# A change to a kernel

A Trainium2 kernel in raw Bass. Each change is traced through the code before it is run; then its result is given, and at the end why.

## The inputs

From the reference program:

~~~python
D_MODEL = 1024
BATCH = 1
SEQ = 256
DEPTH = 1
DEC_BATCH = 8
DEC_SEQ = 1
PAST_LEN = 2048
PAGE_SIZE = 128
D_MIX = D_MODEL
CONV_CH = D_MIX // 2
CONV_WIDTH = 31
GDN_HEADS = 4
GDN_DK = 128
GDN_DV = 128
GDN_QK = GDN_HEADS * GDN_DK
GDN_V = GDN_HEADS * GDN_DV
QKV_CH = 2 * GDN_QK + GDN_V
SHORT_CONV = 4
GDN_CHUNK = 64
N_MEM = 256
X_HEADS = 4
X_HEAD_DIM = D_MODEL // X_HEADS
N_EXPERTS = 32
TOP_K = 4
D_EXPERT = D_MODEL
SWIGLU_LIMIT = 7.0
SWIGLU_ALPHA = 1.702
NORM_EPS = 1e-6
OFF_QKV = 2 * CONV_CH
OFF_Z = OFF_QKV + QKV_CH
OFF_A = OFF_Z + GDN_V
OFF_B = OFF_A + GDN_HEADS
P_IN = OFF_B + GDN_HEADS
kernel_name = 'hymba_conformer_gdn_moe_step'
~~~

The reference program's inputs, by name, type and shape:

~~~text
x_prompt: float32 [1, 256, 1024]
mem_prompt: float32 [1, 256, 1024]
x_sample: float32 [8, 1, 1024]
state_conformer_conv: float32 [1, 8, 30, 512]
state_gdn_conv: float32 [1, 8, 3, 1536]
state_gdn: float32 [1, 8, 4, 128, 128]
cache_mem_k: float32 [1, 8, 256, 4, 256]
cache_mem_v: float32 [1, 8, 256, 4, 256]
w_in: float32 [1, 1024, 3080]
b_glu: float32 [1, 1024]
w_dw: float32 [1, 31, 512]
b_dw: float32 [1, 512]
ln_g: float32 [1, 512]
ln_b: float32 [1, 512]
w_sc: float32 [1, 4, 1536]
a_log: float32 [1, 4]
dt_bias: float32 [1, 4]
g_onorm: float32 [1, 128]
w_out: float32 [1, 1024, 1024]
g_mix: float32 [1, 1024]
g_xattn: float32 [1, 1024]
g_mem: float32 [1, 1024]
w_xq: float32 [1, 1024, 1024]
w_mk: float32 [1, 1024, 1024]
w_mv: float32 [1, 1024, 1024]
w_xo: float32 [1, 1024, 1024]
g_moe: float32 [1, 1024]
w_router: float32 [1, 1024, 32]
b_router: float32 [1, 32]
w_gu: float32 [1, 32, 1024, 2048]
b_gu: float32 [1, 32, 2048]
w_dn: float32 [1, 32, 1024, 1024]
b_dn: float32 [1, 32, 1024]
g_final: float32 [1024]
~~~

## The kernel

This version passes the check below. Parts that the changes do not touch are left out, as marked.

~~~python
import math
from contextlib import ExitStack
import concourse.bass as bass
from concourse import mybir
ALU = mybir.AluOpType
ACT = mybir.ActivationFunctionType
AX = mybir.AxisListType
F32 = mybir.dt.float32
I32 = mybir.dt.int32
U32 = mybir.dt.uint32
P = 128
def pre_moe_jobs(levels, sample_groups):
    jobs = [("gmix",)] + [("xn_t", c) for c in range(8)]
    jobs += [("qkv", 0), ("param", 0), ("param", 1), ("short_hist",), ("ab",), ("qkv", 1), ("ab_t",), ("x_t", 0)]
    for f in range(2, 4):
        jobs += [("qkv", f), ("x_t", f - 1)]
# ... lines 17 to 55 stand in the diff
    return jobs
def bass_hymba_step(nc, a, outs):
# ... lines 58 to 60 left out
    (y_prompt, y_sample, o_conf_p, o_short_p, o_gdn_p, o_mem_k, o_mem_v, o_conf_s, o_short_s, o_gdn_s) = outs
    TP = x_prompt.shape[1]
    TS = x_sample.shape[0]
    T = TP + TS
    D = x_prompt.shape[2]
    KT = D // P
    NT = TP // P
    H = st_gdn.shape[2]
    BH = TS * H
    E = w_gu.shape[1]
    TAPS = w_dw.shape[1]
    HC = TAPS - 1
    SC = w_sc.shape[1]
    HS = SC - 1
    QF = w_sc.shape[2] // P
    CF = w_dw.shape[2] // P
    NMEM = mem_prompt.shape[1]
    XH = cache_k.shape[3]
    XD = cache_k.shape[4]
    LEVELS = 7
# ... lines 81 to 85 left out
    NG = BH // GROUP
    ROWS = [(0, 0, P), (1, P, P), (2, TP, TS)]
    with ExitStack() as ctx:
# ... lines 89 to 92 left out
        def sem(name):
            if name not in sems:
                sems[name] = ctx.enter_context(nc.semaphore(name))
            return sems[name]
        bank = [ctx.enter_context(nc.psum_tensor(f"bank{i}", [P, 512], F32)) for i in range(8)]
        JOB = {key: n for n, key in enumerate(pre_moe_jobs(LEVELS, NG))}
# ... lines 99 to 102 left out
        def ps(key):
            return bank[job(key) % 8]
# ... lines 105 to 115 left out
        def drained(ins, key):
            ins.then_inc(sem(f"drained{job(key) % 8}"), 1)
        def wait_filled(eng, *key):
            eng.wait_ge(sem(f"filled{job(key) % 8}"), uses(key))
        def wait_drained(eng, *key):
            eng.wait_ge(sem(f"drained{job(key) % 8}"), uses(key))
        ring = sb("ring", [P, 12, 2048])
        region_m = sb("region_m", [P, 8192])
        region_p = sb("region_p", [P, 10560])
        scratch = ring[:, 8:12, :].rearrange("p s n -> p (s n)")
        def carve(base, at, n, dims=None, **sizes):
            v = base[:, at:at + n]
            return v.rearrange(dims, **sizes) if dims else v
# ... lines 129 to 135 left out
        hT = sb("hT", [P, KT, T])
        mix = sb("mix", [P, KT, T])
        rn = sb("rn", [P, 2, T])
# ... lines 139 to 146 left out
        inv_len = carve(region_m, 0, 2 * H * T, "p (f t) -> p f t", f=2 * H)
# ... lines 148 to 150 left out
        qkv = carve(region_p, 3204, QF * T, "p (f t) -> p f t", f=QF)
# ... lines 152 to 161 left out
        decay, beta_row, neg_l, inv_x, inv_t = (tiles(scratch, 1024 * i) for i in range(5))
        k_bg, v_beta, k_dec, inv_u, intra, q_g = (tiles(region_m, 1024 * i) for i in range(6))
        v_new = tiles(region_m, 6144)
# ... lines 165 to 179 stand in the diff
        probs = carve(region_p, 4224, 2048, "p (t h m) -> p t h m", t=NT, h=XH)
# ... lines 181 to 195 stand in the diff
        s_pT = mix[:, 6:8, :].rearrange("p a b -> p (a b)")[:, 0:2 * TS * BH].rearrange("p (m b c) -> p m b c", m=2, b=TS)
        x2_sq = carve(region_p, 2112, KT * T)
# ... lines 198 to 226 left out
        q_scratch = nc.dram_tensor("q_scratch", (TS, D), F32, kind="Internal").ap()
# ... lines 228 to 235 left out
        def pcol(name, i):
            return par[:, 0, PR[name] + i:PR[name] + i + 1]
# ... lines 238 to 249 left out
        ge = small[:, 120:144]
        bg = small[:, 144:152]
        s_rhs = small[:, 160:224]
        s_eg = small[:, 224:256]
        s_beta = small[:, 256:288]
        s_kq = small[:, 288:320]
        s_r = small[:, 320:352]
        s_v = small[:, 352:384]
# ... lines 258 to 261 left out
        smx = small[:, 440:444]
# ... lines 263 to 272 left out
        def cols(w, c0):
# ... lines 274 to 283 stand in the diff
        block = ctx.enter_context(nc.Block())
# ... lines 285 to 298 left out
        def _(sp):
            sp.dma_start(x_tok[:, 0, :], x_prompt[0, 0:P, :]).then_inc(sem("x0_in"), 16)
            sp.dma_start(x_tok[0:TS, 2, :], x_sample[:, 0, :]).then_inc(sem("xs_in"), 16)
# ... lines 302 to 314 stand in the diff
                    j = i - NKV
                    if j < TS:
                        sp.wait_ge(sem("k_used"), j + 1)
# ... lines 318 to 323 left out
            for g, (_, w, c0) in enumerate(GROUPS):
# ... lines 325 to 327 left out
                if g == 1:
# ... lines 329 to 331 left out
                        param(PR[name], n, w1[0].rearrange("(c p) -> c p", p=P))
# ... lines 333 to 347 stand in the diff
                if n < 4:
                    wait_filled(sp, *LAST[12 + n])
# ... lines 350 to 355 left out
                    sp.wait_ge(sem("mv_out"), 16)
# ... lines 357 to 369 left out
        def _(pool):
# ... lines 371 to 408 left out
            for j in range(3):
                wait_drained(pool, "tail_g", j)
                c0 = j * 512
# ... lines 412 to 414 left out
            wait_drained(pool, "tail_c")
            pool.dma_start(o_conf_p[0, 0], tail_rows[0:HC, :]).then_inc(sem("tails_out"), 16)
# ... lines 417 to 430 stand in the diff
            for b in range(TS):
                if b >= 4:
# ... lines 433 to 438 stand in the diff
            pool.dma_start(bias_sb[0:E, :], b_gu[0, :, 0:D]).then_inc(sem("biases_in"), 16)
            pool.dma_start(bias_sb[E:2 * E, :], b_gu[0, :, D:2 * D]).then_inc(sem("biases_in"), 16)
# ... lines 441 to 450 left out
        def _(pe):
            def project(key, g, f, src, width, ready=None):
                open_bank(pe, key)
                pe.wait_ge(sem(f"group{g % 4}"), 16 * (g // 4 + 1))
                w = wslot(g)
                for k in range(KT):
                    if ready is not None:
                        ready(k)
                    m = pe.matmul(ps(key)[:, 0:width], w[:, k, f * P:(f + 1) * P], src[:, k, 0:width],
                                  start=(k == 0), stop=(k == KT - 1))
                filled(m, key)
# ... lines 462 to 497 left out
            for key in sorted(JOB, key=JOB.get):
# ... lines 499 to 660 left out
                    pe.wait_ge(sem("s_kq"), 1)
                    filled(pe.matmul(ps(key)[:, 0:BH], ones[:, :], s_kq[:, :], start=True, stop=True), key)
                elif kind in ("s_krow", "s_vrow"):
                    open_bank(pe, key)
                    pe.wait_ge(sem("k_pad" if kind == "s_krow" else "v_pad"), 1)
                    src = k_pad if kind == "s_krow" else v_pad
                    filled(pe.transpose(ps(key)[:, 0:P], src.rearrange("p j r -> p (j r)"), ident[:, :]), key)
# ... lines 668 to 679 stand in the diff
                    open_bank(pe, key)
# ... lines 681 to 696 left out
                elif kind == "mem_t":
                    open_bank(pe, key)
                    if key[1] == 0:
                        pe.wait_ge(sem("mem_in"), 16)
                    for t in range(2):
                        ins = pe.transpose(ps(key)[:, t * P:(t + 1) * P], mem_tok[:, t, key[1] * P:(key[1] + 1) * P],
# ... lines 703 to 709 stand in the diff
                    for k in range(KT):
                        wait_drained(pe, "mem_t", k)
# ... lines 712 to 729 left out
                elif kind == "conv_hist":
                    open_bank(pe, key)
                    pe.wait_ge(sem("conv_rows_in"), 16)
                    for u in range(2):
                        f = 2 * key[1] + u
                        for a2 in range(2):
                            c0 = (2 * u + a2) * 120
                            ins = pe.transpose(ps(key)[:, c0:c0 + 120], conv_rows[0:120, a2, f * P:(f + 1) * P],
                                               ident[0:120, 0:120])
                    filled(ins, key)
# ... lines 740 to 745 stand in the diff
                elif kind == "tail_c":
# ... lines 747 to 759 left out
                elif kind == "w_out":
# ... lines 761 to 781 stand in the diff
                    open_bank(pe, key)
                    for j in range(4):
                        wait_drained(pe, "mk_t", j)
# ... lines 785 to 820 left out
                    pe.wait_ge(sem("s_probs"), 1)
# ... lines 822 to 988 left out
        def _(act):
# ... lines 990 to 997 left out
            def link(ins):
                chain[0] += 1
                ins.then_inc(sem("act_step"), 1)
                act.wait_ge(sem("act_step"), chain[0])
            def ln_exp_table():
                act.preload_act_table_set("natural_log_exp_and_others")
# ... lines 1004 to 1035 left out
            def softplus_parts():
# ... lines 1037 to 1041 left out
                link(act.activation(ealog, alog, ACT.Exp))
                act.activation(eb, ab[:, :, 4:8], ACT.Exp, scale=-1.0).then_inc(sem("softplus"), 1)
# ... lines 1044 to 1049 stand in the diff
                if f == 1:
                    softplus_parts()
# ... lines 1052 to 1057 stand in the diff
                        drained(act.copy(conv_hist[:, 2 * j:2 * j + 2].rearrange("p f b j -> p (f b j)"),
# ... lines 1059 to 1061 left out
            def z_copy(i):
# ... lines 1063 to 1068 stand in the diff
                act.activation(mix_sq[:, f, :], qkv[:, f, :], ACT.Square).then_inc(sem("qk_sq"), 1)
            ln_exp_table()
            act.wait_ge(sem("gs"), 1)
            act.activation(ge, gs, ACT.Exp).then_inc(sem("ge"), 1)
# ... lines 1073 to 1089 left out
                    sem("inv_len"), 1)
# ... lines 1091 to 1093 left out
            def glu_gate(i):
                wait_filled(act, "glu_b", i)
                if i >= 2:
                    wait_drained(act, "glu_a", i - 2)
# ... lines 1098 to 1104 stand in the diff
                    drained(act.copy(inv_x[c].rearrange("p h n -> p (h n)"), ps(key)[:, :]), key)
                elif key[0] == "glu_b":
# ... lines 1107 to 1136 stand in the diff
                                    ACT.Square, accum_out=m_ss[:, t:t + 1]))
# ... lines 1138 to 1142 left out
                drained(act.mul(mk_tok[:, t, hf * 512:(hf + 1) * 512], ps(("mk", j))[:, :], m_rs[:, t:t + 1]),
                        ("mk", j))
# ... lines 1145 to 1150 left out
                drained(act.activation(mix[:, h, :], ps(("o_norm", h))[:, 0:T], ACT.Ln, bias=eps_t[:, 0:1],
                                       scale=1.0 / P), ("o_norm", h))
            for h in range(H):
                wait_drained(act, "o_norm", h)
            act.activation(mix[:, 0:H, :], mix[:, 0:H, :], ACT.Exp, scale=-0.5).then_inc(sem("o_inv_root"), 1)
            def mv_copy(j):
                hf, t = divmod(j, 2)
# ... lines 1158 to 1172 stand in the diff
            act.wait_ge(sem("ln_scaled"), 1)
            for f in range(CF):
# ... lines 1175 to 1181 stand in the diff
            wait_filled(act, "q_s")
            for h in range(XH):
# ... lines 1184 to 1196 stand in the diff
                    for u in range(2):
                        h = 2 * hp + u
                        ins = act.activation(probs[:, t, h, :], ps(("score", t, hp))[:, u * NMEM:(u + 1) * NMEM],
# ... lines 1200 to 1205 stand in the diff
                    drained(act.copy(pT[:, 2 * hp:2 * hp + 2, :, t * P:(t + 1) * P],
# ... lines 1207 to 1209 left out
            drained(act.copy(s_attn_rows, ps(("s_attn", 0))[:, :]), ("s_attn", 0))
# ... lines 1211 to 1285 left out
        def _(dve):
            chain = [0]
            def link(ins):
                chain[0] += 1
                ins.then_inc(sem("dve_step"), 1)
                dve.wait_ge(sem("dve_step"), chain[0])
# ... lines 1292 to 1363 left out
                            ins.then_inc(sem("qkv_conv"), 1)
# ... lines 1365 to 1393 left out
            drained(dve.tensor_copy(gs[:, 0:16], ps(("decay_small",))[:, 0:16]), ("decay_small",))
# ... lines 1395 to 1402 left out
            dve.wait_ge(sem("ge"), 1)
# ... lines 1404 to 1409 left out
                dve.wait_ge(sem("inv_len"), n)
# ... lines 1411 to 1416 left out
            def by_head(key):
                return ps(key)[:, :].rearrange("p (h n) -> p h n", h=H)
# ... lines 1419 to 1432 left out
            def conv_some(n):
                for f, j in conv_steps[:n]:
                    dve.wait_ge(sem("dve_step"), conv_mark[f])
                    src = glu[:, f, j:j + TP]
                    sample = conv[:, f, TP:T]
                    if j == 0:
                        wait_drained(dve, "glu_a", f)
                        ins = dve.tensor_scalar(conv[:, f, 0:TP], src, dw(0, f), pcol("b_dw", f), ALU.mult, ALU.add)
                    elif j < TAPS:
                        ins = dve.scalar_tensor_tensor(out=conv[:, f, 0:TP], in0=src, scalar=dw(j, f),
                                                       in1=conv[:, f, 0:TP], op0=ALU.mult, op1=ALU.add)
                    elif j == TAPS:
                        wait_drained(dve, "conv_hist", f // 2)
                        w = par[:, 1, 0:DW_ROWS].rearrange("p (j f) -> p f j", f=CF)[:, f, 0:HC]
                        ins = dve.tensor_tensor(conv_hist[:, f], conv_hist[:, f],
                                                w.unsqueeze(1).to_broadcast([P, TS, HC]), ALU.mult)
                    elif j == TAPS + 1:
                        ins = dve.tensor_reduce(sample, conv_hist[:, f], AX.X, ALU.add)
                    elif j == TAPS + 2:
                        ins = dve.scalar_tensor_tensor(out=sample, in0=glu[:, f, HC + TP:HC + T], scalar=dw(HC, f),
                                                       in1=sample, op0=ALU.mult, op1=ALU.add)
                    else:
                        dve.tensor_scalar(sample, sample, pcol("b_dw", f), None, ALU.add).then_inc(
                            sem("conv_done"), 1)
                        continue
                    chain[0] += 1
                    ins.then_inc(sem("dve_step"), 1)
                    conv_mark[f] = chain[0]
                del conv_steps[:n]
            order = sorted(JOB, key=JOB.get)
            for key in order[JOB[("inv_t", 0, 0)]:JOB[("w_neg",)]]:
                if key == ("inv_x", 1, 0):
                    unit_vectors(2, range(H))
                    dve.wait_ge(sem("unit"), 2 * H)
                elif key == ("inv_x", 2, 0):
                    dve.tensor_tensor(s_kq.rearrange("p (b h) -> p h b", b=TS), qkv[:, 0:H, TP:T],
# ... lines 1469 to 1474 stand in the diff
                                              qkv[:, H:2 * H, TP + 4 * m:TP + 4 * m + 4].rearrange("p h j -> p j h"))
# ... lines 1476 to 1486 left out
                elif key[0] == "qk":
                    wait_filled(dve, *key)
                    drained(dve.tensor_tensor(intra[key[1]], by_head(key), decay[key[1]], ALU.mult), key)
                elif key[0] == "inv_t":
                    lv, c = key[1:]
# ... lines 1492 to 1505 stand in the diff
                    wait_drained(dve, "glu_b", i)
# ... lines 1507 to 1533 stand in the diff
                    "p (j h) -> p j h", j=4))
            ins.then_inc(sem("v_pad"), 1)
            dve.tensor_tensor(s_kq, s_kq, s_v, ALU.mult).then_inc(sem("s_vn"), 1)
            link(dve.tensor_tensor(s_o, rd[:, :, 0], s_eg, ALU.mult))
# ... lines 1538 to 1554 stand in the diff
            dve.wait_ge(sem("o_inv_root"), 1)
# ... lines 1556 to 1560 left out
                ins = dve.scalar_tensor_tensor(out=conv[:, f, :], in0=ps(("ln_mean",))[:, 0:T],
                                               scalar=-1.0 / (CF * P), in1=conv[:, f, :], op0=ALU.mult, op1=ALU.add)
# ... lines 1563 to 1577 left out
            for b in range(TS):
                dve.wait_ge(sem(f"kv{b % NKV}"), 16 * (b // NKV + 1))
                dve.wait_ge(sem(f"q_bc{b % 4}"), 16 * (b // 4 + 1))
                for m in range(2):
                    for h in range(XH):
                        kb = kv[b % NKV][:, m, h * XD:(h + 1) * XD]
# ... lines 1584 to 1597 stand in the diff
                    c = 4 * t + 2 * hp
# ... lines 1599 to 1603 left out
            for t in range(2):
                for hp in range(2):
                    wait_drained(dve, "score", t, hp)
                    c = 4 * t + 2 * hp
                    link(dve.reciprocal(srec[:, c:c + 2], ssum[:, c:c + 2]))
# ... lines 1609 to 1614 stand in the diff
                for b in range(TS):
# ... lines 1616 to 1634 stand in the diff
            dve.memset(hg, 0.0).then_inc(sem("hg_ready"), 1)
# ... lines 1636 to 1776 left out
~~~

## The check

Each version is built for the chip and then run in the instruction-level simulator with its race detector on. The run must end, and the outputs must be finite and agree with the reference within bounds. A version can fail by a data race, a semaphore race, a deadlock, NaN or inf, wrong values, a read of memory that it has not written, or a refusal by the build. The simulator fills memory that was never written with NaN and refuses most reads of bytes that still belong to an earlier tile.

## Change 1, to the kernel above

~~~diff
--- before.py
+++ after.py
@@ -17,39 +17,37 @@
     jobs += [("conv_hist", j) for j in range(2)]
     for f in range(4, 9):
         jobs += [("qkv", f), ("x_t", f - 1)]
-    jobs += [("qkv", f) for f in range(9, 12)]
-    jobs += [("z", 0), ("decay_small",)]
+        if f == 6:
+            jobs += [("tail_g", 0)]
+    jobs += [("qkv", 9), ("qkv", 10), ("tail_g", 1), ("qkv", 11)]
+    jobs += [("z", 0), ("tail_g", 2), ("decay_small",)]
     jobs += [("decay_row", 0), ("decay_row", 1), ("beta_row", 0), ("beta_row", 1)]
     jobs += [("l2", f) for f in (4, 5, 6, 7, 0, 1, 2, 3)] + [("z", 1), ("kk", 0), ("kk", 1), ("z", 2)]
     jobs += [("inv_t", 0, 0), ("inv_t", 0, 1)]
-    fill = [[(n, i)] for i in range(4) for n in ("glu_b", "glu_a")]
-    fill += [[("v_tok", 0), ("v_tok", 1), ("k_tok", 0), ("k_tok", 1)], [("qk", 0), ("qk", 1)], [("z", 3)]]
+    turned = [[], [("v_tok", 0), ("v_tok", 1)], [("qk", 0), ("qk", 1)], [("k_tok", 0)], [("k_tok", 1)], [], []]
+    solved = [[]] + [[("glu_b", i)] for i in range(4)] + [[("z", 3)], [("s_read", 0), ("s_read", 1)]]
+    merged = [[]] + [[("glu_a", i)] for i in range(4)] + [[("tail_c",), ("s_krow",), ("s_decay",), ("s_kq",)]]
     for lv in range(1, levels):
-        jobs += [("inv_x", lv, 0), ("inv_x", lv, 1)]
-        jobs += fill.pop(0)
-        jobs += [("inv_d", lv, 0), ("inv_d", lv, 1)]
+        jobs += turned[lv] + [("inv_x", lv, 0), ("inv_x", lv, 1)]
+        jobs += solved[lv] + [("inv_d", lv, 0), ("inv_d", lv, 1)]
         if lv < levels - 1:
-            jobs += fill.pop(0)
-            jobs += [("inv_t", lv, 0), ("inv_t", lv, 1)]
-    for f in fill:
-        jobs += f
-    jobs += [("w_neg",), ("v_new", 0), ("state", 0), ("v_new", 1), ("o_t", 0), ("o_t", 1), ("state", 1)]
-    jobs += [("tail_g", j) for j in range(3)] + [("tail_c",)]
-    jobs += [("s_decay",), ("s_kq",), ("s_krow",), ("s_read", 0), ("s_read", 1)] + [("mem_t", c) for c in range(8)]
-    jobs += [("s_rd",), ("mk", 0), ("s_vrow",), ("mk", 1)]
+            jobs += merged[lv] + [("inv_t", lv, 0), ("inv_t", lv, 1)]
+    jobs += [("s_rd",), ("w_neg",), ("v_new", 0), ("mem_t", 0), ("mem_t", 1), ("state", 0), ("o_t", 0), ("s_vrow",)]
+    jobs += [("mem_t", 2), ("mem_t", 3), ("v_new", 1), ("mem_t", 4), ("mem_t", 5), ("state", 1), ("o_t", 1)]
+    jobs += [("mem_t", 6), ("mem_t", 7), ("mk", 0)]
     jobs += [("s_outer", g) for g in range(sample_groups)]
-    jobs += [("mk", 2), ("mk", 3)]
-    jobs += [("o_norm", h) for h in range(4)]
-    jobs += [("mv", 0), ("mv", 1)] + [("mk_t", j) for j in range(4)]
-    jobs += [("ln_mean",), ("mv", 2), ("ln_var",), ("mv", 3)]
+    jobs += [("mk", 1), ("mk", 2), ("mk", 3)]
+    jobs += [("o_norm", h) for h in range(4)] + [("mk_t", j) for j in range(4)]
+    jobs += [("ln_mean",), ("mv", 0), ("ln_var",), ("mv", 1)]
     jobs += [("w_out", d) for d in range(8)]
-    jobs += [("q_s",), ("x_norm",)] + [("xq", d) for d in range(8)] + [("s_score_t",)]
+    jobs += [("q_s",), ("x_norm",)] + [("xq", d) for d in range(8)]
     for t in range(2):
         jobs += [("score", t, 0), ("score", t, 1)]
+    jobs += [("mv", 2), ("s_score_t",), ("mv", 3)]
     for t in range(2):
         jobs += [("prob_t", t, 0), ("prob_t", t, 1)]
-        jobs += [("s_prob_t",)] if t == 0 else [("s_attn", 0)]
-    jobs += [("attn", d) for d in range(8)] + [("s_attn", 1), ("s_attn_t",)]
+    jobs += [("s_prob_t",)] + [("attn", d) for d in range(4)] + [("s_attn", 0), ("attn", 4), ("attn", 5)]
+    jobs += [("s_attn", 1), ("attn", 6), ("attn", 7), ("s_attn_t",)]
     jobs += [("xo", d) for d in range(8)]
     jobs += [("logits",), ("moe_norm",), ("h_tok", 0), ("h_tok", 1), ("logits_t",)] + [("h_tok", i) for i in range(2, 6)]
     jobs += [("position",)]
@@ -165,15 +163,15 @@
         w_neg = carve(region_m, 7168, 512, "p (h n) -> p h n", h=H)
         state = carve(region_m, 7680, 512, "p (h n) -> p h n", h=H)
         state_out = carve(scratch, 5120, 512, "p (h n) -> p h n", h=H)
-        s_state = carve(scratch, 0, BH * P, "p (c n) -> p c n", c=BH)
+        s_state = [carve(base, 0, BH * P // 2, "p (c n) -> p c n", c=BH // 2) for base in (region_p, scratch)]
         conv_rows = carve(scratch, 5632, 1024, "p (a n) -> p a n", a=2)
         conv_hist = carve(scratch, 6656, CF * TS * HC, "p (f b j) -> p f b j", f=CF, b=TS)
         tail_rows = carve(scratch, 7616, 512)
         tail_g_rows = [conv_rows[0:HS + TS, 0, :], conv_rows[0:HS + TS, 1, :], tail_rows[64:64 + HS + TS, :]]
         memT = carve(region_m, 0, KT * NMEM, "p (c t) -> p c t", c=KT)
         mkT = carve(region_m, 2048, KT * NMEM, "p (c t) -> p c t", c=KT)
-        mem_tok = carve(region_m, 4096, 2 * D, "p (t d) -> p t d", t=2)
-        mk_tok = mem_tok
+        mem_tok = carve(region_p, 3204, 2 * D, "p (t d) -> p t d", t=2)
+        mk_tok = carve(region_m, 4096, 2 * D, "p (t d) -> p t d", t=2)
         mv_tok = carve(region_m, 6144, 2 * D, "p (t d) -> p t d", t=2)
         qT = carve(region_p, 0, KT * T, "p (c t) -> p c t", c=KT)
         oT = carve(region_p, 2112, KT * T, "p (c t) -> p c t", c=KT)
@@ -181,15 +179,16 @@
         pT = carve(region_p, 6272, 2048, "p (h u t) -> p h u t", h=XH, u=2)
         q_bc = carve(region_p, 6272, 4096, "p (s n) -> p s n", s=4)
         kv = [v.rearrange("p (t d) -> p t d", t=2)
-              for v in [ring[:, 8 + i, :] for i in range(4)] + [region_m[:, 0:2048], region_m[:, 4096:6144]]]
+              for v in [ring[:, 8 + i, :] for i in range(4)] + [region_m[:, 4096:6144]]]
         NKV = len(kv)
         s_sc = sb("s_sc", [P, 2, BH])
         k_pad = rn[:, 0, 0:P].rearrange("p (j r) -> p j r", j=4)
         v_pad = rn[:, 0, P:2 * P].rearrange("p (j r) -> p j r", j=4)
         k_row = rn[:, 1, 0:P]
         qk_s = rn[:, 1, P:P + 64].rearrange("p (m f j) -> p m f j", m=2, f=2 * H)
-        s_prod = [carve(region_p, 512 * m, 512) for m in range(2)]
-        v_blocks = carve(region_p, 1024, 8 * P, "p (r n) -> p r n", r=8)
+        v_s = rn[:, 1, P + 64:P + 64 + BH]
+        s_prod = [carve(region_p, 2112 + 512 * m, 512) for m in range(2)]
+        v_blocks = carve(region_p, 5252, 8 * P, "p (r n) -> p r n", r=8)
         s_pr = mix[0:BH, 0, 0:NMEM]
         q_s = mix[0:TS, 2:6, :].rearrange("p a b -> p (a b)")[:, 0:D]
         s_attn_rows = mix[:, 2:4, :].rearrange("p a b -> p (a b)")[:, 0:512]
@@ -274,10 +273,10 @@
             return w[0, :, c0:c0 + 512].rearrange("(k p) n -> p k n", p=P)
         GROUPS = [("qkv", w_in, 1024), ("qkv", w_in, 1536), ("qkv", w_in, 2048), ("z", w_in, 2560),
                   ("glu_b", w_in, 512), ("glu_a", w_in, 0), ("mk", w_mk, 0), ("mk", w_mk, 512),
-                  ("mv", w_mv, 0), ("mv", w_mv, 512), ("w_out", w_out, 0), ("w_out", w_out, 512),
-                  ("xq", w_xq, 0), ("xq", w_xq, 512), ("xo", w_xo, 0), ("xo", w_xo, 512)]
+                  ("mv", w_mv, 0), ("w_out", w_out, 0), ("w_out", w_out, 512), ("xq", w_xq, 0), ("xq", w_xq, 512),
+                  ("mv", w_mv, 512), ("xo", w_xo, 0), ("xo", w_xo, 512)]
         LAST = [("qkv", 3), ("qkv", 7), ("qkv", 11), ("z", 3), ("glu_b", 3), ("glu_a", 3), ("mk", 1), ("mk", 3),
-                ("mv", 1), ("mv", 3), ("w_out", 3), ("w_out", 7), ("xq", 3), ("xq", 7), ("xo", 3), ("xo", 7)]
+                ("mv", 1), ("w_out", 3), ("w_out", 7), ("xq", 3), ("xq", 7), ("mv", 3), ("xo", 3), ("xo", 7)]
         def wslot(g):
             return ring[:, 2 * (g % 4):2 * (g % 4) + 2, :].rearrange("p s n -> p (s n)").rearrange(
                 "p (k n) -> p k n", k=KT)
@@ -302,13 +301,11 @@
             sp.dma_start(x_tok[:, 1, :], x_prompt[0, P:2 * P, :]).then_inc(sem("x1_in"), 16)
             def load_kv(i):
                 if i == 0:
-                    sp.wait_ge(sem("s_state_out"), 16)
+                    sp.wait_ge(sem("s_state_out"), 32)
                     sp.wait_ge(sem("tails_out"), 16 * 8)
                     sp.wait_ge(sem("conv_done"), CF)
                     sp.wait_ge(sem("state_p_out"), 16)
                 if i == 4:
-                    wait_filled(sp, "mv", 3)
-                if i == 5:
                     wait_filled(sp, "mk_t", 3)
                     sp.wait_ge(sem("mk_out"), 16)
                 if i >= NKV:
@@ -333,15 +330,20 @@
                     param(PR["w_sc"], SC * QF, w_sc[0].rearrange("j (f p) -> (j f) p", p=P))
                     sp.dma_start(rows[0:DW_ROWS, 1, :], w_dw[0].rearrange("j (f p) -> (j f) p", p=P)).then_inc(
                         sem("param_in"), 16)
+                if g == 7:
+                    for j in range(3):
+                        wait_filled(sp, "tail_g", j)
+                    sp.wait_ge(sem("qkv_conv"), QF)
+                    half = st_gdn[0].rearrange("(m b) h k v -> m k (b h) v", m=2)
+                    sp.dma_start(s_state[0], half[0]).then_inc(sem("s_state_in"), 16)
+                    for c in range(NT):
+                        wait_drained(sp, "qk", c)
+                    sp.dma_start(s_state[1], half[1]).then_inc(sem("s_state_in"), 16)
+                    wait_drained(sp, "k_tok", 1)
+                    sp.dma_start(mem_tok, mem_prompt[0].rearrange("(t p) d -> p t d", p=P)).then_inc(sem("mem_in"), 16)
                 if g >= 4:
                     wait_filled(sp, *LAST[g - 4])
                 sp.dma_start(wslot(g), cols(w, c0)).then_inc(sem(f"group{g % 4}"), 16)
-                if g == 8:
-                    wait_drained(sp, "inv_d", LEVELS - 1, 1)
-                    sp.dma_start(s_state, st_gdn[0].rearrange("b h k v -> k (b h) v")).then_inc(sem("s_state_in"), 16)
-                    wait_drained(sp, "state", 1)
-                    wait_drained(sp, "o_t", 1)
-                    sp.dma_start(mem_tok, mem_prompt[0].rearrange("(t p) d -> p t d", p=P)).then_inc(sem("mem_in"), 16)
             for i in range(NKV, 2 * TS):
                 load_kv(i)
             for n in (0, 1, 4, 5, 6, 7, 2, 3):
@@ -417,14 +419,13 @@
             pool.dma_start(o_conf_s[0, :, HC - 1, :], tail_rows[HC:HC + TS, :]).then_inc(sem("tails_out"), 16)
             for g in range(NG):
                 wait_drained(pool, "s_outer", g)
-            pool.dma_start(o_gdn_s[0].rearrange("b h k v -> k (b h) v"), s_state).then_inc(sem("s_state_out"), 16)
+            half = o_gdn_s[0].rearrange("(m b) h k v -> m k (b h) v", m=2)
+            for m in range(2):
+                pool.dma_start(half[m], s_state[m]).then_inc(sem("s_state_out"), 16)
             for t in range(2):
                 for hf in range(2):
                     wait_drained(pool, "mk", 2 * hf + t)
             pool.dma_start(o_mem_k[0, 0].rearrange("(t p) h d -> p t (h d)", p=P), mk_tok).then_inc(sem("mk_out"), 16)
-            for t in range(4):
-                wait_drained(pool, "mv", t)
-            pool.dma_start(o_mem_v[0, 0].rearrange("(t p) h d -> p t (h d)", p=P), mv_tok).then_inc(sem("mv_out"), 16)
             wait_drained(pool, "q_s")
             pool.dma_start(q_scratch, q_s).then_inc(sem("q_scratch"), 16)
             pool.wait_ge(sem("q_scratch"), 16)
@@ -433,6 +434,9 @@
                     pool.wait_ge(sem("k_used"), b - 3)
                 pool.dma_start(q_bc[:, b % 4, :], q_scratch[b:b + 1, :].to_broadcast([P, D])).then_inc(
                     sem(f"q_bc{b % 4}"), 16)
+            for t in range(4):
+                wait_drained(pool, "mv", t)
+            pool.dma_start(o_mem_v[0, 0].rearrange("(t p) h d -> p t (h d)", p=P), mv_tok).then_inc(sem("mv_out"), 16)
             for d in range(8):
                 wait_drained(pool, "attn", d)
             wait_filled(pool, "s_attn", 1)
@@ -668,12 +672,12 @@
                 elif kind == "s_read":
                     m = key[1]
                     open_bank(pe, key)
-                    pe.wait_ge(sem("s_state_in"), 16)
+                    pe.wait_ge(sem("s_state_in"), 32)
                     pe.wait_ge(sem("k_pad"), 1)
                     for j in range(4):
                         b = 4 * m + j
                         ins = pe.matmul(ps(key)[32 * j:32 * j + 32, :], qk_s[:, m, :, :].rearrange("p f j -> p (f j)"),
-                                        s_state[:, b * H:(b + 1) * H, :].rearrange("p c n -> p (c n)"), start=True,
+                                        s_state[m][:, j * H:(j + 1) * H, :].rearrange("p c n -> p (c n)"), start=True,
                                         stop=True)
                     filled(ins, key)
                 elif kind == "s_rd":
@@ -703,7 +707,7 @@
                                            ident[:, :])
                     filled(ins, key)
                 elif kind in ("mk", "mv"):
-                    g = (6 if kind == "mk" else 8) + key[1] // 2
+                    g = (6, 7)[key[1] // 2] if kind == "mk" else (8, 13)[key[1] // 2]
                     t = key[1] % 2
                     open_bank(pe, key)
                     pe.wait_ge(sem(f"group{g % 4}"), 16 * (g // 4 + 1))
@@ -740,6 +744,7 @@
                 elif kind == "tail_g":
                     open_bank(pe, key)
                     for u in range(4):
+                        wait_drained(pe, "qkv", 4 * key[1] + u)
                         ins = pe.transpose(ps(key)[0:HS + TS, u * P:(u + 1) * P],
                                            u_raw[:, 4 * key[1] + u, TP:TP + HS + TS], ident[:, :])
                     filled(ins, key)
@@ -761,21 +766,21 @@
                     if key[1] == 0:
                         pe.wait_ge(sem("mix_conv"), CF)
                         pe.wait_ge(sem("mix_gdn"), 1)
-                    project(key, 10 + key[1] // 4, key[1] % 4, mix, T)
+                    project(key, 9 + key[1] // 4, key[1] % 4, mix, T)
                 elif kind == "x_norm":
                     token_sums(key, x2_sq, "x2_sum", 4)
                 elif kind == "xq":
-                    project(key, 12 + key[1] // 4, key[1] % 4, hT, T)
+                    project(key, 11 + key[1] // 4, key[1] % 4, hT, T)
                 elif kind == "q_s":
                     open_bank(pe, key)
-                    pe.wait_ge(sem("group0"), 16 * 4)
-                    pe.wait_ge(sem("group1"), 16 * 4)
+                    for g in (11, 12):
+                        pe.wait_ge(sem(f"group{g % 4}"), 16 * (g // 4 + 1))
                     for k in range(KT):
                         pe.wait_ge(sem("h_xattn"), k + 1)
                         for h in range(XH):
                             c0 = (h % 2) * XD
                             ins = pe.matmul(ps(key)[32 * h:32 * h + TS, 0:XD], hT[:, k, TP:T],
-                                            wslot(12 + h // 2)[:, k, c0:c0 + XD], start=(k == 0), stop=(k == KT - 1))
+                                            wslot(11 + h // 2)[:, k, c0:c0 + XD], start=(k == 0), stop=(k == KT - 1))
                     filled(ins, key)
                 elif kind == "score":
                     t, hp = key[1:]
@@ -1044,6 +1049,9 @@
             def silu_qkv(f):
                 act.wait_ge(sem("qkv_conv"), f + 1)
                 act.activation(qkv[:, f, :], qkv[:, f, :], ACT.Silu).then_inc(sem("qkv_silu"), 1)
+            def tail_g(j):
+                wait_filled(act, "tail_g", j)
+                drained(act.copy(tail_g_rows[j], ps(("tail_g", j))[0:HS + TS, :]), ("tail_g", j))
             for f in range(QF):
                 wait_filled(act, "qkv", f)
                 drained(act.copy(u_raw[:, f, HS:HS + T], ps(("qkv", f))[:, 0:T]), ("qkv", f))
@@ -1052,6 +1060,8 @@
                 if 1 <= f <= 8:
                     wait_filled(act, "x_t", f - 1)
                     drained(act.copy(xT[:, f - 1, :], ps(("x_t", f - 1))[:, 0:T]), ("x_t", f - 1))
+                if f in (6, 10):
+                    tail_g(f // 4 - 1)
                 if f == 4:
                     for j in range(2):
                         wait_filled(act, "conv_hist", j)
@@ -1063,6 +1073,7 @@
                 wait_filled(act, "z", i)
                 drained(act.copy(zg[:, i, :], ps(("z", i))[:, 0:T]), ("z", i))
             z_copy(0)
+            tail_g(2)
             silu_qkv(QF - 1)
             for f in range(2 * H):
                 act.wait_ge(sem("qkv_silu"), f + 1)
@@ -1098,7 +1109,7 @@
                 drained(act.activation(sig[:, i % 2, :], ps(("glu_b", i))[:, 0:T], ACT.Sigmoid,
                                        bias=pcol("b_glu", CF + i)), ("glu_b", i))
             order = sorted(JOB, key=JOB.get)
-            for key in order[JOB[("inv_t", 0, 0)]:JOB[("w_neg",)]]:
+            for key in order[JOB[("inv_t", 0, 0)]:JOB[("mk", 0)]]:
                 if key[0] == "inv_x":
                     lv, c = key[1:]
                     wait_filled(act, *key)
@@ -1107,30 +1118,32 @@
                     glu_gate(key[1])
                 elif key[0] == "z":
                     z_copy(key[1])
-            for i in range(H):
-                wait_drained(act, "z", i)
-            wait_filled(act, "w_neg")
-            drained(act.mul(w_neg.rearrange("p h n -> p (h n)"), ps(("w_neg",))[:, :], -1.0), ("w_neg",))
-            for c in range(NT):
-                wait_filled(act, "v_new", c)
-                drained(act.copy(v_new[c].rearrange("p h n -> p (h n)"), ps(("v_new", c))[:, :]), ("v_new", c))
-            for j in range(3):
-                wait_filled(act, "tail_g", j)
-                drained(act.copy(tail_g_rows[j], ps(("tail_g", j))[0:HS + TS, :]), ("tail_g", j))
-            wait_filled(act, "tail_c")
-            drained(act.copy(tail_rows[0:HC + TS, :], ps(("tail_c",))[0:HC + TS, :]), ("tail_c",))
-            ln_exp_table()
-            wait_filled(act, "s_decay")
-            act.activation(s_eg, ps(("s_decay",))[:, 0:BH], ACT.Exp)
-            drained(act.copy(s_beta, ps(("s_decay",))[:, BH:2 * BH]), ("s_decay",))
-            wait_filled(act, "s_krow")
-            drained(act.copy(k_row, ps(("s_krow",))[:, 0:P]), ("s_krow",))
-            for m in range(2):
-                wait_filled(act, "s_read", m)
-                drained(act.copy(s_prod[m], ps(("s_read", m))[:, :]), ("s_read", m))
-            for c in range(8):
-                wait_filled(act, "mem_t", c)
-                drained(act.mul(memT[:, c, :], ps(("mem_t", c))[:, 0:NMEM], pcol("mem", c)), ("mem_t", c))
+                elif key[0] == "tail_c":
+                    wait_filled(act, "tail_c")
+                    drained(act.copy(tail_rows[0:HC + TS, :], ps(("tail_c",))[0:HC + TS, :]), ("tail_c",))
+                elif key[0] == "s_krow":
+                    wait_filled(act, "s_krow")
+                    drained(act.copy(k_row, ps(("s_krow",))[:, 0:P]), ("s_krow",))
+                elif key[0] == "s_decay":
+                    ln_exp_table()
+                    wait_filled(act, "s_decay")
+                    act.activation(s_eg, ps(("s_decay",))[:, 0:BH], ACT.Exp)
+                    drained(act.copy(s_beta, ps(("s_decay",))[:, BH:2 * BH]), ("s_decay",))
+                elif key[0] == "s_read":
+                    m = key[1]
+                    wait_filled(act, "s_read", m)
+                    drained(act.copy(s_prod[m], ps(("s_read", m))[:, :]), ("s_read", m))
+                elif key[0] == "w_neg":
+                    wait_filled(act, "w_neg")
+                    drained(act.mul(w_neg.rearrange("p h n -> p (h n)"), ps(("w_neg",))[:, :], -1.0), ("w_neg",))
+                elif key[0] == "v_new":
+                    c = key[1]
+                    wait_filled(act, "v_new", c)
+                    drained(act.copy(v_new[c].rearrange("p h n -> p (h n)"), ps(("v_new", c))[:, :]), ("v_new", c))
+                elif key[0] == "mem_t":
+                    c = key[1]
+                    wait_filled(act, "mem_t", c)
+                    drained(act.mul(memT[:, c, :], ps(("mem_t", c))[:, 0:NMEM], pcol("mem", c)), ("mem_t", c))
             act.wait_ge(sem("mem_in"), 16)
             for t in range(2):
                 link(act.activation(mkT[:, 4 * t:4 * t + 4, :].rearrange("p c n -> p (c n)"), mem_tok[:, t, :],
@@ -1158,15 +1171,13 @@
                 wait_filled(act, "mv", j)
                 drained(act.mul(mv_tok[:, t, hf * 512:(hf + 1) * 512], ps(("mv", j))[:, :], m_rs[:, t:t + 1]),
                         ("mv", j))
-            mv_copy(0)
-            mv_copy(1)
             for j in range(4):
                 wait_filled(act, "mk_t", j)
                 drained(act.copy(mkT[:, 2 * j:2 * j + 2, :].rearrange("p a b -> p (a b)"), ps(("mk_t", j))[:, :]),
                         ("mk_t", j))
             wait_drained(act, "ln_mean")
             act.activation(glu[:, :, 0:T], conv, ACT.Square).then_inc(sem("ln_sq"), 1)
-            mv_copy(2)
+            mv_copy(0)
             act.wait_ge(sem("o_scaled"), 1)
             inv_root(("ln_var",), T, 1.0 / (CF * P))
             act.activation(zg, zg, ACT.Silu).then_inc(sem("z_silu"), 1)
@@ -1175,7 +1186,7 @@
                 act.activation(mix[:, f, :], conv[:, f, :], ACT.Silu, scale=pcol("ln_g", f),
                                bias=pcol("ln_b", f)).then_inc(sem("mix_conv"), 1)
             ln_exp_table()
-            mv_copy(3)
+            mv_copy(1)
             for d in range(8):
                 gain_and_square("w_out", d, "xattn", x2_sq, "h_xattn", "x2_sq")
             token_roots(("x_norm",), P, x2_rs, "x2_rs", eps_t[:, 3:4])
@@ -1184,13 +1195,10 @@
                 ins = act.mul(q_s[:, h * XD:(h + 1) * XD], ps(("q_s",))[32 * h:32 * h + TS, 0:XD],
                               x2_rs[32 * h:32 * h + TS, 2:3])
             drained(ins, ("q_s",))
+            act.wait_ge(sem("s_state_out"), 32)
             for d in range(8):
                 wait_filled(act, "xq", d)
                 drained(act.copy(qT[:, d, :], ps(("xq", d))[:, 0:T]), ("xq", d))
-            act.wait_ge(sem("s_neg_max"), 1)
-            act.wait_ge(sem("q_scratch"), 16)
-            act.activation(s_pr, ps(("s_score_t",))[0:BH, 0:NMEM], ACT.Exp, bias=smx[0:BH, 0:1],
-                           accum_out=smx[0:BH, 1:2]).then_inc(sem("s_exp"), 1)
             for t in range(2):
                 for hp in range(2):
                     act.wait_ge(sem("neg_max"), 2 * t + hp + 1)
@@ -1200,6 +1208,12 @@
                                              ACT.Exp, scale=x2_rs[:, t:t + 1], bias=nmx[:, 4 * t + h:4 * t + h + 1],
                                              accum_out=ssum[:, 4 * t + h:4 * t + h + 1])
                     drained(ins, ("score", t, hp))
+            mv_copy(2)
+            act.wait_ge(sem("s_neg_max"), 1)
+            act.wait_ge(sem("q_scratch"), 16)
+            act.activation(s_pr, ps(("s_score_t",))[0:BH, 0:NMEM], ACT.Exp, bias=smx[0:BH, 0:1],
+                           accum_out=smx[0:BH, 1:2]).then_inc(sem("s_exp"), 1)
+            mv_copy(3)
             for t in range(2):
                 for hp in range(2):
                     wait_filled(act, "prob_t", t, hp)
@@ -1469,6 +1483,7 @@
                                       qkv[:, H:2 * H, TP:T], ALU.mult).then_inc(sem("s_kq"), 1)
                     dve.tensor_tensor(q_g[1], q_g[1], qkv[:, 0:H, P:2 * P], ALU.mult).then_inc(sem("q_g"), 1)
                     dve.wait_ge(sem("pad_zero"), 1)
+                    dve.tensor_copy(v_s.rearrange("p (b h) -> p h b", b=TS), qkv[:, 2 * H:3 * H, TP:T])
                     for m in range(2):
                         dve.tensor_copy(qk_s[:, m, :, :], qkv[:, 0:2 * H, TP + 4 * m:TP + 4 * m + 4])
                         ins = dve.tensor_copy(k_pad[:, :, 4 * m:4 * m + 4],
@@ -1492,14 +1507,17 @@
                     wait_filled(dve, *key)
                     drained(dve.tensor_copy(inv_t[c].rearrange("p h n -> p (h n)"), ps(key)[:, :]), key)
                     if c == 1 and lv >= 2:
-                        conv_some(10)
+                        conv_some({2: 10, 3: 10, 4: 13, 5: 13}[lv])
                 elif key[0] == "inv_d":
                     lv, c = key[1:]
                     wait_filled(dve, *key)
                     drained(dve.copy_predicated(inv_u[c], masks[:, lv, :].bitcast(U32).unsqueeze(1).to_broadcast(
                         [P, H, P]), by_head(key)), key)
                     if c == 1 and 3 <= lv < LEVELS - 1:
-                        conv_some(6)
+                        conv_some(7)
+                elif key[0] == "s_kq":
+                    wait_filled(dve, "s_kq")
+                    drained(dve.tensor_copy(s_kq[:, :], ps(("s_kq",))[:, 0:BH]), ("s_kq",))
                 elif key[0] == "glu_a":
                     i = key[1]
                     wait_filled(dve, *key)
@@ -1507,27 +1525,12 @@
                     drained(dve.scalar_tensor_tensor(out=glu[:, i, HC:HC + T], in0=ps(key)[:, 0:T],
                                                      scalar=pcol("b_glu", i), in1=sig[:, i % 2, :], op0=ALU.add,
                                                      op1=ALU.mult), key)
-            wait_filled(dve, "state", 0)
-            drained(dve.tensor_copy(state.rearrange("p h n -> p (h n)"), ps(("state", 0))[:, :]), ("state", 0))
-            for c in range(NT):
-                wait_filled(dve, "o_t", c)
-                drained(dve.tensor_copy(mix[:, H:2 * H, c * P:(c + 1) * P], by_head(("o_t", c))), ("o_t", c))
-            wait_filled(dve, "state", 1)
-            wait_drained(dve, "state", 0)
-            for h in range(H):
-                ins = dve.scalar_tensor_tensor(out=state_out[:, h, :], in0=state[:, h, :],
-                                               scalar=ge[:, 12 + h:13 + h], in1=ps(("state", 1))[:, h * P:(h + 1) * P],
-                                               op0=ALU.mult, op1=ALU.add)
-            drained(ins, ("state", 1))
             wait_drained(dve, "s_decay")
-            wait_filled(dve, "s_kq")
-            drained(dve.tensor_copy(s_kq[:, :], ps(("s_kq",))[:, 0:BH]), ("s_kq",))
             wait_drained(dve, "s_kq")
             wait_filled(dve, "s_rd")
             rd = ps(("s_rd",))[:, 0:2 * BH].rearrange("p (c j) -> p c j", j=2)
             link(dve.tensor_tensor(s_r, rd[:, :, 1], s_eg, ALU.mult))
-            link(dve.tensor_tensor(s_v.rearrange("p (b h) -> p h b", b=TS), qkv[:, 2 * H:3 * H, TP:T],
-                                   s_r.rearrange("p (b h) -> p h b", b=TS), ALU.subtract))
+            link(dve.tensor_tensor(s_v, v_s, s_r, ALU.subtract))
             link(dve.tensor_tensor(s_v, s_v, s_beta, ALU.mult))
             for m in range(2):
                 ins = dve.tensor_copy(v_pad[:, :, 4 * m:4 * m + 4], s_v[:, 16 * m:16 * m + 16].rearrange(
@@ -1538,17 +1541,33 @@
             dve.wait_ge(sem("s_vn"), 1)
             drained(dve.tensor_tensor(mix[:, H:2 * H, TP:T], s_o.rearrange("p (b h) -> p h b", b=TS),
                                       s_kq.rearrange("p (b h) -> p h b", b=TS), ALU.add), ("s_rd",))
-            conv_some(8)
+            def o_rows(c):
+                wait_filled(dve, "o_t", c)
+                drained(dve.tensor_copy(mix[:, H:2 * H, c * P:(c + 1) * P], by_head(("o_t", c))), ("o_t", c))
+            wait_filled(dve, "state", 0)
+            drained(dve.tensor_copy(state.rearrange("p h n -> p (h n)"), ps(("state", 0))[:, :]), ("state", 0))
+            o_rows(0)
             wait_filled(dve, "s_vrow")
             drained(dve.tensor_tensor(v_blocks, ps(("s_vrow",))[:, 0:P].unsqueeze(1).to_broadcast([P, 8, P]),
                                       fold[:, 0:8].unsqueeze(2).to_broadcast([P, 8, P]), ALU.mult), ("s_vrow",))
-            conv_some(12)
+            conv_some(6)
+            wait_filled(dve, "state", 1)
+            wait_drained(dve, "state", 0)
+            for h in range(H):
+                ins = dve.scalar_tensor_tensor(out=state_out[:, h, :], in0=state[:, h, :],
+                                               scalar=ge[:, 12 + h:13 + h], in1=ps(("state", 1))[:, h * P:(h + 1) * P],
+                                               op0=ALU.mult, op1=ALU.add)
+            drained(ins, ("state", 1))
+            o_rows(1)
+            conv_some(8)
             for b in range(NG):
                 wait_filled(dve, "s_outer", b)
+                m, j = divmod(b, 4)
                 for h in range(H):
-                    c = b * H + h
-                    ins = dve.scalar_tensor_tensor(out=s_state[:, c, :], in0=s_state[:, c, :],
-                                                   scalar=s_eg[:, c:c + 1], in1=ps(("s_outer", b))[:, h * P:(h + 1) * P],
+                    c = j * H + h
+                    ins = dve.scalar_tensor_tensor(out=s_state[m][:, c, :], in0=s_state[m][:, c, :],
+                                                   scalar=s_eg[:, b * H + h:b * H + h + 1],
+                                                   in1=ps(("s_outer", b))[:, h * P:(h + 1) * P],
                                                    op0=ALU.mult, op1=ALU.add)
                 drained(ins, ("s_outer", b))
             conv_some(len(conv_steps))
@@ -1584,14 +1603,6 @@
                         ins = dve.tensor_tensor_reduce(kb, kb, q_bc[:, b % 4, h * XD:(h + 1) * XD], 1.0, 0.0,
                                                        ALU.mult, ALU.add, s_sc[:, m, b * XH + h:b * XH + h + 1])
                 ins.then_inc(sem("k_used"), 1)
-            wait_filled(dve, "s_score_t")
-            link(dve.tensor_reduce(smx[0:BH, 0:1], ps(("s_score_t",))[0:BH, 0:NMEM], AX.X, ALU.max))
-            dve.tensor_scalar(smx[0:BH, 0:1], smx[0:BH, 0:1], -1.0, None, ALU.mult).then_inc(
-                sem("s_neg_max"), 1)
-            dve.wait_ge(sem("s_exp"), 1)
-            drained(dve.reciprocal(smx[0:BH, 2:3], smx[0:BH, 1:2]), ("s_score_t",))
-            wait_drained(dve, "s_score_t")
-            dve.tensor_scalar(s_pr, s_pr, smx[0:BH, 2:3], None, ALU.mult).then_inc(sem("s_probs"), 1)
             for t in range(2):
                 for hp in range(2):
                     wait_filled(dve, "score", t, hp)
@@ -1609,6 +1620,14 @@
                     for u in range(2):
                         dve.tensor_scalar(probs[:, t, 2 * hp + u, :], probs[:, t, 2 * hp + u, :],
                                           srec[:, c + u:c + u + 1], None, ALU.mult).then_inc(sem("probs"), 1)
+            wait_filled(dve, "s_score_t")
+            link(dve.tensor_reduce(smx[0:BH, 0:1], ps(("s_score_t",))[0:BH, 0:NMEM], AX.X, ALU.max))
+            dve.tensor_scalar(smx[0:BH, 0:1], smx[0:BH, 0:1], -1.0, None, ALU.mult).then_inc(
+                sem("s_neg_max"), 1)
+            dve.wait_ge(sem("s_exp"), 1)
+            drained(dve.reciprocal(smx[0:BH, 2:3], smx[0:BH, 1:2]), ("s_score_t",))
+            wait_drained(dve, "s_score_t")
+            dve.tensor_scalar(s_pr, s_pr, smx[0:BH, 2:3], None, ALU.mult).then_inc(sem("s_probs"), 1)
             wait_filled(dve, "s_prob_t")
             dve.wait_ge(sem("s_pT_zero"), 1)
             for m in range(2):
@@ -1616,19 +1635,23 @@
                     c = m * BH + b * XH
                     ins = dve.tensor_copy(s_pT[:, m, b, b * XH:(b + 1) * XH], ps(("s_prob_t",))[:, c:c + XH])
             drained(ins, ("s_prob_t",))
-            for d in range(8):
+            def attn_rows(d):
                 wait_filled(dve, "attn", d)
                 drained(dve.tensor_copy(oT[:, d, 0:TP], ps(("attn", d))[:, 0:TP]), ("attn", d))
+            for d in range(6):
+                attn_rows(d)
             wait_filled(dve, "s_attn", 1)
             wait_drained(dve, "s_attn", 0)
             drained(dve.tensor_tensor(s_attn_rows, s_attn_rows, ps(("s_attn", 1))[:, :], ALU.add), ("s_attn", 1))
+            for d in range(6, 8):
+                attn_rows(d)
             wait_filled(dve, "s_attn_t")
-            for d in range(8):
-                c = (d % 4) * P + (d // 4) * BH + d // 2
-                part = [ps(("s_attn_t",))[:, c + m * 2 * BH:c + m * 2 * BH + BH - XH + 1:XH] for m in range(2)]
-                dve.tensor_copy(oT[:, d, TP:T], part[0]).then_inc(sem("s_o_first"), 1)
-                dve.wait_ge(sem("s_o_first"), d + 1)
-                ins = dve.tensor_tensor(oT[:, d, TP:T], oT[:, d, TP:T], part[1], ALU.add)
+            v = ps(("s_attn_t",))[:, :].rearrange("p (e u m q b h) -> p e u m q b h", e=2, u=2, m=2, q=2, b=TS)
+            for q in range(2):
+                for e in range(2):
+                    h = 2 * q + e
+                    ins = dve.tensor_reduce(oT[:, 2 * h:2 * h + 2, TP:T], v[:, e, :, :, q, :, h].rearrange(
+                        "p u m b -> p u b m"), AX.X, ALU.add)
             drained(ins, ("s_attn_t",))
             dve.memset(y_rows, 0.0).then_inc(sem("y_ready"), 1)
             dve.memset(hg_rows, 0.0).then_inc(sem("hg_rows_ready"), 1)
~~~

### Trace

1. The diff in order.
 - Job list: `tail_g` moves among the `qkv` jobs, `v_tok`, `qk`, `k_tok` move into the inverse levels, sample jobs and `mem_t` move early, `mv` 2 and 3 move after the scores. Banks follow job number modulo 8.
 - Layout: `s_state` becomes two halves (region_p 0..2048, scratch 0..2048). `mem_tok` moves to region_p 3204, `s_prod` to 2112, `v_blocks` to 5252; `v_s` is new; `kv` drops to 5 slots.
 - `GROUPS`/`LAST`: second `mv` becomes group 13.
 - SP: waits of 32; state and memory loads move to g == 7.
 - Pool: two state stores; `mv_out` store later.
 - PE: `s_read`, group numbers, `wait_drained(pe, "qkv", ...)`.
 - ACT: `tail_g` early, key loop extended to `("mk", 0)`, later `mv_copy`, wait on `s_state_out`.
 - DVE: convolution counts, `s_kq`, `v_s`, state order, `tensor_reduce` for `oT`.

2. Sizes: T = 264, QF = 12, H = 4. `qkv` is region_p 3204..6372. `mem_tok` is 3204..5252, which is f 0 to 6 and most of f 7. Does its load cross a reader? SP first does `wait_drained(sp, "k_tok", 1)`. That job stands after `inv_x` 3, so after DVE has gone through key `("inv_x", 2, 0)`, where `s_kq`, `q_g`, `v_s`, `qk_s` and `k_pad` are read from `qkv`. The old late read of `qkv[:, 2 * H:3 * H, TP:T]` is now the `v_s` copy there. This closes.

3. `s_state[0]` on region_p 0..2048: SP waits for three `tail_g` fills and `qkv_conv` of 12, after which the printed readers of `u_raw` are done. `s_state[1]` on scratch 0..2048 covers `decay` and `beta_row`; `wait_drained(sp, "qk", c)` for both c follows the `intra` product. `qT` at 0..2112 reuses the first half, and `act.wait_ge(sem("s_state_out"), 32)` precedes its first write.

4. `tail_g` order: job 0 follows `qkv` 6 and `x_t` 5; ACT at f = 6 drains both, then copies. Job 1 follows `qkv` 10 and ACT copies at f = 10. Job 2 needs `qkv` 8 to 11 drained, which ACT does before `z_copy(0)`. No cycle. `conv_rows` has been read by `conv_hist` transposes earlier on PE.

5. `mem_t` on region_m: `memT[:, c]` is 256c..256c+256. Jobs 0 to 3 write 0..1024, which is `k_bg`, after `v_new` 0 and so after `w_neg`. Jobs 4 to 7 write 1024..2048, `v_beta`, after `v_new` 1 in PE order, and the Trainium skill says matmuls complete in program order. Closed by `wait_filled(act, "mem_t", c)`.

6. Region_m has another tenant at 0: `inv_len = carve(region_m, 0, 2 * H * T, ...)`, 8*264 = 2112 words. Row f is 264f..264f+264. Row 3 is 792..1056; rows 4 to 7 are 1056..2112. `v_beta` is `tiles(region_m, 1024)`, tile 0 at 1024..1536, so it crosses row 3 in 1024..1056 (columns 232..263) and part of rows 4 and 5.

7. When does `v_beta` get written, and when is row 3 last read? `v_tok` is now `turned[1]`, before `("inv_x", 1, 0)`. The DVE loop walks `order[JOB[("inv_t", 0, 0)]:...]`, and the printed ACT branches hold no `v_tok`, so its drain is on DVE, in lines left out. The sequence on DVE is `inv_t` 0 0, `inv_t` 0 1, `v_tok` 0, `v_tok` 1, then `if key == ("inv_x", 1, 0): unit_vectors(2, range(H))`. That call waits on `inv_len` of n = 2 and scales heads 0 to 3. Before the change `v_tok` came after all levels, behind this call.

8. Could something order ACT's root for heads 0 to 3 before the `v_tok` drain? `dve.wait_ge(sem("inv_len"), n)` with n = 2 is the only printed wait on the second increment, and it now stands after the write. Bank reuse: counting from the first `l2` as 0, the jobs are `l2` 0..7 (f 4,5,6,7,0,1,2,3), `z` 1 at 8, `kk` 9 and 10, `z` 2 at 11, `inv_t` 12 and 13, `v_tok` 14 and 15. Job 14 reuses job 6's bank and job 15 job 7's, so PE waits only for the drains of `l2` 2 and `l2` 3. The increment of `inv_len` comes from a later ACT activation (lines 1073 to 1093, partly left out), which nothing printed puts before the DVE write.

9. Two consequences, if `inv_len` is indexed by f as its shape says. ACT's write of 1024..1056 and DVE's `v_beta[0]` write have no printed order. Then DVE's `unit_vectors` reads bytes its own preceding drain wrote with no wait on that drain; the Trainium skill says a same-engine read after write on VectorE without a semaphore can be stale. Even in a lucky order, either q head 3 tokens 232 to 263 get value data, or `v_beta` gets the root.

10. Remaining places. Convolution counts sum to 10+7+10+7+13+7+13 = 67, and `glu_a` lv-1 still comes before `inv_t` lv. Group 13 takes slot 1 after `w_out` 3, and `q_s` waits on groups 11 and 12. `kv[4]` waits on `mk_out`. The `oT` view: d = 4q+2e+u, h = 2q+e, offset 128(2e+u)+64m+32q+4b+h, the same as the old index. DVE order of `s_rd`, `state` 0, `o_t` 0, `s_vrow` matches PE's job order, so no cycle shows.

11. Weighing: the other moves close by printed waits. The open fault is `v_beta` over the tail of `inv_len`, met in the first inverse level. Its row order and the `v_tok` drain are in lines left out, which leaves some doubt. The race detector would meet the unordered accesses before values are compared, so the forecast is a data race, with wrong values as the next likeliest.

Verdict before the run: it fails with a data race (chance of passing: 27 in 100).

### Result

The version failed with a data race.

~~~text
RaceCondition: Single-core race (core 0)
WRITE(region_m) without proper synchronization with prior op WRITE(region_m) which is Activation instruction #84, but this WRITE is only synchronized with Activation instructions through #83.
Prior Instruction I-3093 : ACT Activation wait:S[drained4]>=7 out=[dt.float32@region_m_set:[[8192, 128], [1, 1056]]] in=[dt.float32@region_m_set:[[8192, 128], [1, 1056]], dt.float32@eps_t_set+1:[[4, 128], [1, 1]], -0.5, 0] func=ActivationFunctionType.Exp  update:S[inv_len]++1
Current Instruction I-3739 : DVE TensorTensor wait:S[filled3]>=8 out=[dt.float32@region_m_set+1024:[[8192, 128], [1, 512]]] in=[dt.float32@bank3_set:[[512, 128], [1, 512]], dt.float32@small_set+72:[[512, 128], [1, 4], [0, 128]]] op=AluOpType.mult  update:S[drained3]++1
~~~

## Trying a fix

Steps 7 to 9 found it. I-3739, DVE's `v_beta[0]` write at 1024..1536, meets I-3093, ACT instruction #84, which writes 0..1056; only #83 is covered. `v_tok` must follow `unit_vectors(2, range(H))`, so a bare wait on `inv_len` would still destroy row 3 before its read.

~~~diff
--- before.py
+++ after.py
@@ -25,5 +25,5 @@
     jobs += [("l2", f) for f in (4, 5, 6, 7, 0, 1, 2, 3)] + [("z", 1), ("kk", 0), ("kk", 1), ("z", 2)]
     jobs += [("inv_t", 0, 0), ("inv_t", 0, 1)]
-    turned = [[], [("v_tok", 0), ("v_tok", 1)], [("qk", 0), ("qk", 1)], [("k_tok", 0)], [("k_tok", 1)], [], []]
+    turned = [[], [], [("v_tok", 0), ("v_tok", 1), ("qk", 0), ("qk", 1)], [("k_tok", 0)], [("k_tok", 1)], [], []]
     solved = [[]] + [[("glu_b", i)] for i in range(4)] + [[("z", 3)], [("s_read", 0), ("s_read", 1)]]
     merged = [[]] + [[("glu_a", i)] for i in range(4)] + [[("tail_c",), ("s_krow",), ("s_decay",), ("s_kq",)]]
~~~

With `v_tok` in `turned[2]`, DVE passes `("inv_x", 1, 0)` first: it waits for the second `inv_len`, reads row 3 and waits for `unit` of 8. `v_tok`, `qk`, `k_tok` keep their order, and banks follow the new job numbers on every engine, so no cycle is expected. The main risk is a second race in the early loads or the shared regions, hidden so far because the run stopped here. Chance of passing: 66 in 100.

The patched version passed the check.

The run confirms the new order: the race is gone, and none that it could have hidden shows in the simulator; the patched version was not run on a chip. It cures the fault, since `unit_vectors(2, range(H))` and the wait on `unit` now precede both `v_tok` drains, with no wait added. It gives up only the place of `v_tok` ahead of level 1; the jobs still stand earlier than level 5. The body of `unit_vectors` is mostly left out, so that it reads row 3 rests on its call and on the shape of `inv_len`.

## Why change 1 failed

The rule comes from the message and the code: two engines' writes to the same bytes need an ordering semaphore. The wait on `filled3` proves that PE filled the bank and, by the message, covers ACT only through #83; it says nothing of the Exp, #84.

In the kernel before the change `v_tok` stood in level 5, after `("inv_x", 5, 1)`, so the waits at `("inv_x", 1, 0)` protected it.

A chip would be exposed too: the Trainium skill (The Big Picture) calls unsynced concurrent access a real hazard.

The trace in hindsight. Steps 6 to 8 decided it: the overlap, the job order on DVE, and a bank count that reaches only `l2` 2 for `v_tok` 0, matching `filled3` and `drained4` in the message.

Step 7 is false where it says that `v_tok` came after all levels: the old `fill` list put `v_tok`, `k_tok` and `qk` in level 5, still behind that call, so step 1 is also wrong if it means that they move into the levels from outside.

Step 6 is loose where it says that tile 0 crosses "part of rows 4 and 5": row 4, 1056..1320, lies wholly inside 1024..1536, and only row 5 is crossed in part. The race is on 1024..1056, so nothing turns on it.

Step 9 has two false claims. "`v_beta` gets the root": the Exp reads the same bytes in place, so a late one would leave exp(-0.5 * value + bias), with the bias from `eps_t`. "its own preceding drain wrote": the `v_tok` 1 drain lies between, and the Trainium skill (VectorE: DVE Perf Modes) says that one intervening DVE op removes that staleness.

The message settles the doubts of steps 8, 9 and 11: DVE drains `v_tok`, and the Exp covers the first four rows. Steps 7 to 9 leaned on left-out lines. In the patched version `unit_vectors` comes first, so the staleness doubt does not arise.

To carry over. When a job is moved earlier in a schedule, check what its output buffer aliases, and whether the last writer and the last reader of those bytes are still ordered before it, by its engine's own waits or by a chain of waits through other engines.
